# A change to a kernel

A Trainium2 kernel in raw Bass. Each change is traced through the code before it is run; then its result is given, and at the end why.

## The inputs

From the reference program:

~~~python
D_MODEL = 1024
BATCH = 1
SEQ = 512
DEPTH = 4
N_MIXERS = 3
N_HEADS = 16
HEAD_DIM = 64
Q_DIM = N_HEADS * HEAD_DIM
N_KV_HEADS = 4
GQA_GROUP = N_HEADS // N_KV_HEADS
WINDOW = 128
BLOCK = 128
GMLP_WIDTH = D_MODEL
GMLP_CHUNK = 128
GMLP_GROUPS = 8
GMLP_GROUP_DIM = GMLP_WIDTH // GMLP_GROUPS
KV_RANK = 128
IDX_HEADS = 8
IDX_DIM = 64
TOPK_MAX = 256
REL_BUCKETS = 32
REL_MAX_DIST = 128
D_FF = 2816
CONV_WIDTH = 3
EPS = 1e-6
SWA_IN = (N_HEADS + 2 * N_KV_HEADS) * HEAD_DIM
DSA_SPLITS = (Q_DIM, Q_DIM + KV_RANK, Q_DIM + KV_RANK + IDX_HEADS * IDX_DIM, Q_DIM + KV_RANK + IDX_HEADS * IDX_DIM + IDX_DIM)
DSA_IN = DSA_SPLITS[3] + IDX_HEADS
kernel_name = 'hybrid_swa_gmlp_dsa_convffn'
~~~

The reference program's inputs, by name, type and shape:

~~~text
x: float32 [1, 512, 1024]
rel_bias: float32 [32, 16]
l0_norm_pre_mix: float32 [1024]
l0_norm_post_mix: float32 [1024]
l0_attn_w_in: float32 [1024, 1536]
l0_attn_sinks: float32 [16]
l0_attn_w_out: float32 [1024, 1024]
l0_norm_pre_ffn: float32 [1024]
l0_norm_post_ffn: float32 [1024]
l0_ffn_w_up: float32 [1024, 5632]
l0_ffn_conv_w: float32 [3, 5632]
l0_ffn_conv_b: float32 [5632]
l0_ffn_w_down: float32 [2816, 1024]
l1_norm_pre_mix: float32 [1024]
l1_norm_post_mix: float32 [1024]
l1_gmlp_w_in: float32 [1024, 2048]
l1_gmlp_ln_g: float32 [1024]
l1_gmlp_ln_b: float32 [1024]
l1_gmlp_w_s: float32 [8, 128, 128]
l1_gmlp_b_s: float32 [8, 128]
l1_gmlp_w_out: float32 [1024, 1024]
l1_norm_pre_ffn: float32 [1024]
l1_norm_post_ffn: float32 [1024]
l1_ffn_w_up: float32 [1024, 5632]
l1_ffn_conv_w: float32 [3, 5632]
l1_ffn_conv_b: float32 [5632]
l1_ffn_w_down: float32 [2816, 1024]
l2_norm_pre_mix: float32 [1024]
l2_norm_post_mix: float32 [1024]
l2_dsa_w_in: float32 [1024, 1736]
l2_dsa_kv_norm: float32 [128]
l2_dsa_kidx_norm: float32 [64]
l2_dsa_w_uk: float32 [128, 16, 64]
l2_dsa_w_uv: float32 [128, 16, 64]
l2_dsa_w_out: float32 [1024, 1024]
l2_norm_pre_ffn: float32 [1024]
l2_norm_post_ffn: float32 [1024]
l2_ffn_w_up: float32 [1024, 5632]
l2_ffn_conv_w: float32 [3, 5632]
l2_ffn_conv_b: float32 [5632]
l2_ffn_w_down: float32 [2816, 1024]
l3_norm_pre_mix: float32 [1024]
l3_norm_post_mix: float32 [1024]
l3_attn_w_in: float32 [1024, 1536]
l3_attn_sinks: float32 [16]
l3_attn_w_out: float32 [1024, 1024]
l3_norm_pre_ffn: float32 [1024]
l3_norm_post_ffn: float32 [1024]
l3_ffn_w_up: float32 [1024, 5632]
l3_ffn_conv_w: float32 [3, 5632]
l3_ffn_conv_b: float32 [5632]
l3_ffn_w_down: float32 [2816, 1024]
~~~

## The kernel

This version passes the check below. Parts that the changes do not touch are left out, as marked.

~~~python
import math
from contextlib import ExitStack
import numpy as np
import concourse.bass as bass
from concourse import mybir
P = 128
D = 1024
SEQ = 512
DEPTH = 4
KT = D // P
TT = SEQ // P
HEADS = 16
HD = 64
# ... lines 14 to 20 left out
BUCKETS = 32
MAX_DIST = 128
EPS = 1e-6
RING = 4
RAW = 4
AHEAD = RING
KINDS = [i % 3 for i in range(DEPTH)]
IN_SLABS = {0: 12, 1: 16, 2: 16}
OUT_SLABS = D // P
UP_SLABS = 2 * FFT
LAYER_SLABS = [IN_SLABS[k] + OUT_SLABS + UP_SLABS + FFT for k in KINDS]
BASE = [sum(LAYER_SLABS[:i]) for i in range(DEPTH)]
# ... lines 33 to 39 left out
REV = 384
# ... lines 41 to 48 left out
def build(nc, slabs, x_in, gains, conv, sinks, rel_bias, onehot, wsT, ln_g, ln_b, b_s, kv_g, kidx_g, out):
# ... lines 50 to 53 left out
    bias_dram = nc.dram_tensor("bias_dram", [P, HEADS, 2 * P], f32, kind="Internal").ap()
    bias_rows = nc.dram_tensor("bias_rows", [HEADS, REV], f32, kind="Internal").ap()
    with ExitStack() as ctx:
        def sb(name, shape, dt=f32):
            return ctx.enter_context(nc.sbuf_tensor(name, shape, dt))
        def sem(name):
            return ctx.enter_context(nc.semaphore(name))
        raw = sb("raw", [P, RAW, D])
        w_hi = sb("w_hi", [P, RING, D], f32r)
        w_lo = sb("w_lo", [P, RING, D], f32r)
        x = sb("x", [P, TT, D])
        h_hi = sb("h_hi", [P, KT, SEQ], f32r)
        h_lo = sb("h_lo", [P, KT, SEQ], f32r)
# ... lines 67 to 72 left out
        work = sb("work", [P, 4, D])
        bias = sb("bias", [P, HEADS, 2 * P])
        g_post = sb("g_post", [P, D])
        g_pre = sb("g_pre", [P, D])
        conv_sb = sb("conv_sb", [P, DEPTH, UP_SLABS, 4])
        ident = sb("ident", [P, P])
        ident16 = sb("ident16", [P, P], bf16)
        sink_sb = sb("sink_sb", [P, 2, HEADS])
        nsink = sb("nsink", [P, 2, HEADS])
        kv_gain = sb("kv_gain", [P, P])
        kidx_gain = sb("kidx_gain", [P, HD])
        rb_sb = sb("rb_sb", [BUCKETS, HEADS])
        ss = sb("ss", [P, 16])
        ms = sb("ms", [P, 16])
        eps = sb("eps", [P, 1])
        rt = sb("rt", [P, 16])
        rinv = sb("rinv", [P, 16])
# ... lines 90 to 97 left out
        ps = ctx.enter_context(nc.psum_tensor("ps", [P, 8, SEQ], f32))
        raw_in = [sem(f"raw_in{r}") for r in range(RAW)]
        hi_made = sem("hi_made")
        lo_made = sem("lo_made")
        early_in = [sem(f"early_in{j}") for j in range(4)]
        early_hi = sem("early_hi")
        early_lo = sem("early_lo")
        w_used = sem("w_used")
        x_loaded = [sem(f"x_loaded{t}") for t in range(TT)]
        consts_in = sem("consts_in")
        rows_in = sem("rows_in")
        gains_in = sem("gains_in")
        layer_in = sem("layer_in")
        consts_made = sem("consts_made")
        rows_mm = sem("rows_mm")
        rows_sb = sem("rows_sb")
        rows_out = sem("rows_out")
        bias_in = sem("bias_in")
        bias_ready = sem("bias_ready")
        nsink_made = sem("nsink_made")
        m_done = sem("m_done")
        squared = sem("squared")
        post_rt = sem("post_rt")
# ... lines 121 to 126 stand in the diff
        xn_T = sem("xn_T")
        h_hi_made = sem("h_hi_made")
        h_made = sem("h_made")
        tap2 = sem("tap2")
        tap1 = sem("tap1")
        tap0 = sem("tap0")
        silu_done = sem("silu_done")
# ... lines 134 to 189 left out
        top_rep = sem("top_rep")
        mask_made = sem("mask_made")
        out_done = sem("out_done")
        K_AT, Q_AT, QI_AT, SC_AT, KI_AT = 8, 16, 0, 4, 7
        WS = act[:, 8:10, :].rearrange("p a (g t) -> p (a g) t", t=P)
        LNG = act[:, 10:12, :]
        LNB = act[:, 12:14, :]
# ... lines 197 to 207 stand in the diff
            EARLY_TILES[out_end] = (0, 8) if kind == 2 else (8, 16)
            if L + 1 < DEPTH:
                EARLY_TILES[out_end + UP_SLABS + FFT] = (0, 16)
        flat_act_r = act_r.rearrange("p a b -> p (a b)")
        early_raw = bias.rearrange("p h s -> p (h s)").rearrange("p (j d) -> p j d", j=EARLY)
        def passed(c):
            return sum(n <= c for n in EARLY_TILES)
        def early(c):
            return any(0 <= c - n < EARLY for n in EARLY_TILES)
        def made(c):
            return c + 1 - EARLY * passed(c)
        def early_made(c):
            n = max(b for b in EARLY_TILES if b <= c)
            return EARLY * (passed(n) - 1) + c - n + 1
# ... lines 222 to 238 left out
        def toks(t):
            return slice(t * P, (t + 1) * P)
# ... lines 241 to 249 left out
        def at_places(flat, start, d, i):
            first, second = ((t + 1) * P for t in at_tiles(d))
# ... lines 252 to 261 left out
        SW_SCORES, SW_PT, SW_Q, SW_OUT, SW_DEN = 0, 2, 4, 6, 7
# ... lines 263 to 271 left out
        def sw_probs_T(d, i):
            start = sum(2 * (width(t) + 1) for t in range(TT)) + D * (d % 2) + SEQ * i
# ... lines 274 to 276 left out
        def sw_outputs(c):
            if c < 2:
                return a_hi[:, c, :], a_lo[:, c, :]
            return h_hi[:, c - 2, :], h_lo[:, c - 2, :]
        block = ctx.enter_context(nc.Block())
        @block.sync
# ... lines 283 to 307 stand in the diff
            def ring_slabs(first, end):
                loops = (end - first) // RAW
                with sp.Fori(0, loops) as i:
                    for r in range(RAW):
                        ring(first + r, i)
                for c in range(first + RAW * loops, end):
                    ring(c)
            def early_slabs(n):
                sets = passed(n) - 1
                if sets:
                    sp.wait_ge(early_lo, EARLY * sets)
                for j in range(EARLY):
                    sp.dma_start(early_raw[:, j, :], slabs[n + j]).then_inc(early_in[j], 16)
            for L, kind in enumerate(KINDS):
                n1 = BASE[L] + IN_SLABS[kind] + OUT_SLABS
                n2 = n1 + UP_SLABS + FFT
                if kind == 1:
                    ring_slabs(BASE[L] + EARLY, n1 - RAW)
# ... lines 326 to 332 stand in the diff
                        sp.wait_ge(at_added, 2 * DOUBLES)
                    early_slabs(n1)
                if L + 1 < DEPTH:
                    ring_slabs(n1 + EARLY, n2 - RAW)
                    early_slabs(n2)
# ... lines 338 to 344 stand in the diff
            pool.memset(ident16[:, :], 0.0).then_inc(consts_made, 1)
            pool.memset(eps[:, :], EPS).then_inc(consts_made, 1)
            pool.wait_ge(consts_made, 3)
            for m in (ident, ident16):
                pool.affine_select(out=m[:, :], in_=m[:, :], compare_op=ALU.not_equal, fill=1.0, base=0,
                                   pattern=[[-1, P]], channel_multiplier=1).then_inc(consts_made, 1)
            def mask_bias(a, kind):
                pool.wait_ge(bias_in, 16 * (a + 1))
                cur = bias[:, :, P:2 * P]
                pool.affine_select(out=cur, in_=cur, compare_op=ALU.is_ge, fill=MASKED, base=0,
                                   pattern=[[0, HEADS], [-1, P]], channel_multiplier=1).then_inc(bias_ready, 1)
                prev = bias[:, :, 0:P]
                if kind == 0:
                    pool.wait_ge(bias_ready, BIAS_READY[a] - 1)
                    pool.affine_select(out=prev, in_=prev, compare_op=ALU.is_gt, fill=MASKED, base=0,
                                       pattern=[[0, HEADS], [1, P]], channel_multiplier=-1).then_inc(bias_ready, 1)
            def swa_probs(L):
# ... lines 362 to 369 left out
                for d in range(DOUBLES):
                    pool.wait_ge(sw_recip, DOUBLES * s + d + 1)
                    for b in tiles_of(d):
                        w = width(b)
                        probs = sw_scored(b)[:, :, 0:w]
                        pool.tensor_tensor(probs, probs, rden[:, b, :].unsqueeze(2).to_broadcast([P, 2, w]), ALU.mult)\
# ... lines 376 to 379 left out
            def at_probs(n):
                for d in range(DOUBLES):
                    pool.wait_ge(at_recip, d + 1)
                    for i, b in enumerate(at_tiles(d)):
                        j, probs = 2 * (d % 2) + i, at_scored(d, i)
                        pool.tensor_tensor(probs, probs, rden[:, j, :].unsqueeze(2).to_broadcast([P, 2, (b + 1) * P]),
                                           ALU.mult).then_inc(at_norm, 1)
# ... lines 387 to 399 stand in the diff
                    pool.affine_select(out=WS, in_=WS, compare_op=ALU.is_ge, fill=0.0, base=0,
                                       pattern=[[0, GROUPS], [1, P]], channel_multiplier=-1).then_inc(ws_masked, 1)
                elif kind == 0:
                    mask_bias(ATT[L], kind)
                if kind == 2:
                    split_lo(BASE[L] + EARLY, BASE[L] + 10)
                    for b in range(1, TT):
                        pool.wait_ge(isc_sum, 2 * (IDX_STEPS - TT + 1 + b))
                        last = act[:, SC_AT + b - 1, toks(b)]
# ... lines 409 to 411 left out
                    split_lo(BASE[L] + 10, BASE[L] + 19)
# ... lines 413 to 417 left out
        def _(sc):
            squares = [0]
            def split_hi(c, i=0):
                if isinstance(i, int) and c + 4 * i >= SLABS:
                    return
                sc.wait_ge(raw_in[c % RAW], 64 // RAW * i + 16 * (c // RAW + 1 - passed(c)))
                if made(c) > RING:
                    sc.wait_ge(w_used, 4 * i + (c - (RING + EARLY if early(c - RING) else RING) + 1))
                sc.activation(w_hi[:, c % RING, :], raw[:, c % RAW, :], ACT.Copy).then_inc(hi_made, 1)
            def split_early(c):
                n = max(b for b in EARLY_TILES if b <= c)
                sc.wait_ge(early_in[c - n], 16 * passed(n))
                sc.activation(weight(0, c), early_raw[:, c - n, :], ACT.Copy).then_inc(early_hi, 1)
            def root_table():
                sc.activation(rt[:, 15:16], eps[:, 0:1], ACT.Sqrt)
            def load_gains(k, post=True, pre=True):
                if k > 0 and post:
                    sc.wait_ge(xn_made, TT * k)
                    sc.dma_start(g_post[:, :], gains[2 * k - 1].partition_broadcast(P)).then_inc(gains_in, 16)
# ... lines 437 to 447 stand in the diff
                    if squares[0]:
                        sc.wait_ge(squared, squares[0])
                    sc.activation(places, source, ACT.Square, accum_out=ss[:, column:column + 1]).then_inc(squared, 1)
                    squares[0] += 1
                    sc.wait_ge(squared, squares[0])
                    sc.activation(rt[:, column:column + 1], ss[:, column:column + 1], ACT.Sqrt,
                                  bias=eps[:, 0:1], scale=1.0 / D).then_inc(done, 1)
                def root_post(t):
                    if t < TT - 1:
                        sc.wait_ge(m_done, (TT - 1) * (k - 1) + t + 1)
                    else:
                        sc.wait_ge(w_used, n)
                    root(two(work[:, 1, :]), ps[:, 2 * t:2 * t + 2, :], t, post_rt)
                def root_pre(t):
                    if post:
                        sc.wait_ge(x_new, TT * (k - 1) + t + 1)
                    else:
                        sc.wait_ge(x_loaded[t], 16)
                    root(work[:, 1, :], x[:, t, :], 4 + t, pre_rt)
                def hi(t):
                    sc.wait_ge(xn_T, TT * k + t + 1)
                    sc.activation(h_hi[:, :, toks(t)], ps[:, 2 * t:2 * t + 2, :].rearrange(
                        "p a (k t) -> p (a k) t", t=P), ACT.Copy).then_inc(h_hi_made, 1)
# ... lines 471 to 487 stand in the diff
                    if c < tiles - 4 and not (isinstance(i, int) and 4 * i + c < 2):
                        sc.wait_ge(w_used, 4 * i + (n0 + c - 1))
                    sc.wait_ge(consts_in, 16 * EXTRA)
                    sc.activation(input_places(c, tiles)[0], act[:, 4 * i + c, :], ACT.Copy).then_inc(a_hi_made, 1)
                if first:
                    a_part(0)
                    a_part(1)
                    return
                loops = (tiles - 5) // 4
                if loops:
                    with sc.Fori(0, loops) as i:
                        for j in range(4):
                            a_part(j + 2, i)
                            split_hi(n0 + j + AHEAD, i)
                for c in range(4 * loops, tiles - 6):
# ... lines 503 to 507 left out
                for j in range(2):
                    if n < SLABS:
                        sc.wait_ge(a_made, parts - tiles + 8 if j == 0 else parts)
# ... lines 511 to 514 left out
            def attention(L):
# ... lines 516 to 523 left out
                def exps(d):
                    for i in range(2):
                        j, scored = 2 * (d % 2) + i, at_scored(d, i)
                        sc.wait_ge(at_added, 2 * d + i + 1)
                        for e in range(2):
                            last = sc.activation(scored[:, e, :], scored[:, e, :], ACT.Exp, bias=negm[:, j, e:e + 1],
                                                 scale=-1.0, accum_out=den[:, j, e:e + 1])
                    last.then_inc(at_exp, 1)
                def a_part(c):
                    sc.wait_ge(at_o_ev, 2 * c + 2)
                    if c == 2:
                        sc.wait_ge(w_used, nw)
                    sc.activation(sw_outputs(c)[0], act[:, Q_AT + c, :], ACT.Copy).then_inc(a_hi_made, 1)
                for d in range(DOUBLES + AT_VALUES_LAG + 1):
# ... lines 538 to 541 left out
                    if d == 0:
                        sc.wait_ge(w_used, nw)
                        sc.activation(act[:, Q_AT + PAIRS - 1, :], ps[:, 7, :], ACT.Copy, scale=HD ** -0.5).then_inc(q_ev, 1)
                        split_hi(n + 15 + AHEAD)
                    if d == DOUBLES - 1:
                        sc.dma_start(g_pre[:, :], gains[4 * L + 2].partition_broadcast(P)).then_inc(gains_in, 16)
# ... lines 548 to 555 left out
            def swa_mix(L):
# ... lines 557 to 566 left out
                def exps(d):
                    sc.wait_ge(sw_sink, 2 * (D0 + d + 1))
                    for i, b in enumerate(tiles_of(d)):
                        w = width(b) + 1
                        sc.wait_ge(sw_added, 2 * (D0 + d) + i + 1)
                        for e in range(2):
                            places = sw_scored(b)[:, e, 0:w]
                            last = sc.activation(places, places, ACT.Exp, bias=negm[:, b, e:e + 1], scale=-1.0,
                                                 accum_out=ps[:, SW_DEN, 2 * b + e:2 * b + e + 1])
# ... lines 576 to 618 left out
            def dsa_in(L):
                n, a = BASE[L], ATT[L]
                sc.wait_ge(w_used, n + 2)
# ... lines 622 to 624 left out
                for t in range(TT):
                    last = sc.activation(work[:, 1, SEQ + HD * t:SEQ + HD * t + HD], pin[:, t, P:P + HD], ACT.Square,
                                         accum_out=ss[:, 12 + t:13 + t])
                last.then_inc(ix_ss, 1)
                sc.wait_ge(ix_ms, 1)
                sc.activation(rt[:, 8:16], ms[:, 8:16], ACT.Sqrt).then_inc(ix_rt, 1)
                split_hi(n + AHEAD)
                split_hi(n + 1 + AHEAD)
                def evac_qi(m):
                    sc.wait_ge(w_used, n + 2 + m + 1)
# ... lines 635 to 653 left out
                def evac_q(m, used):
                    sc.wait_ge(w_used, used)
                    sc.activation(act[:, Q_AT + m, :], ps[:, 4 + m % 4, :], ACT.Copy, scale=HD ** -0.5).then_inc(q_ev, 1)
                    split_hi(used - 1 + AHEAD)
                evac_q(0, n + 7)
                for o in range(16):
                    if o % 8 == 7:
                        sc.wait_ge(w_used, n + 7 + o // 8 + 1)
# ... lines 662 to 669 left out
            def ffn_up(L, n0):
                def pair(c, i=0):
                    par = c % 2
                    n = 4 * i + (n0 + 2 * c)
                    for e in range(2):
                        sc.wait_ge(w_used, n + e + 1)
                        if not e and not (isinstance(i, int) and i == 0):
                            sc.wait_ge(gated, 2 * i + (FFT * L + c - 1))
                        sc.wait_ge(consts_in, 16 * EXTRA)
                        t = 4 * i + (2 * c + e)
                        sc.activation(work[:, par, e * SEQ:(e + 1) * SEQ], ps[:, 2 * par + e, :], ACT.Identity,
                                      bias=conv_sb[:, L, t, 3:4], scale=conv_sb[:, L, t, 2:3]).then_inc(tap2, 1)
                    split_hi(n0 + 2 * c + AHEAD, i)
                    sc.wait_ge(tap0, 4 * i + (UP_SLABS * L + 2 * c + 1))
                    sc.activation(work[:, par, 0:SEQ], work[:, par, 0:SEQ], ACT.Silu).then_inc(silu_done, 1)
                    split_hi(n0 + 2 * c + 1 + AHEAD, i)
                for c in range(2):
                    pair(c)
                with sc.Fori(1, FFT // 2 - 1) as i:
                    for c in range(2):
                        pair(c, i)
# ... lines 691 to 700 stand in the diff
                if kind == 1:
                    sc.dma_start(WS, wsT).then_inc(layer_in, 16)
                    sc.dma_start(LNG, ln_g.rearrange("(a b) -> a b", a=2).partition_broadcast(P)).then_inc(layer_in, 16)
                    sc.dma_start(LNB, ln_b.rearrange("(a b) -> a b", a=2).partition_broadcast(P)).then_inc(layer_in, 16)
                    sc.dma_start(BS, b_s.partition_broadcast(P)).then_inc(layer_in, 16)
                    gmlp_in(L)
                    ready, r0 = mix_u, 0
                    down(n0 + IN_SLABS[kind], OUT_SLABS, ready, r0, first=True)
                else:
                    if L:
                        load_bias(L)
# ... lines 712 to 716 left out
                n1 = n0 + IN_SLABS[kind]
# ... lines 718 to 728 left out
        def _(ve):
            def split_lo(c, i=0):
                if isinstance(i, int) and c + 4 * i >= SLABS:
                    return
                if c in AFTER_POOL.values() and isinstance(i, int) and i == 0:
                    ve.wait_ge(lo_made, made(c) - 1)
                ve.wait_ge(hi_made, 4 * i + made(c))
                ve.tensor_tensor(w_lo[:, c % RING, :], raw[:, c % RAW, :], w_hi[:, c % RING, :].bitcast(f32),
                                 ALU.subtract).then_inc(lo_made, 1)
            def split_early(c):
                j = c - max(b for b in EARLY_TILES if b <= c)
                ve.wait_ge(early_hi, early_made(c))
                ve.tensor_tensor(weight(1, c), early_raw[:, j, :], weight(0, c).bitcast(f32),
                                 ALU.subtract).then_inc(early_lo, 1)
            def norms(k, n):
                post, pre = k > 0, k < 2 * DEPTH
                p0, q0 = TT * (k - 1), TT * k
                if k == 0:
                    ve.wait_ge(gains_in, 16)
                else:
                    ve.wait_ge(gains_in, 32 * k + (16 if pre else 0))
                def y(t):
                    ve.wait_ge(post_rt, p0 + t + 1)
                    ve.reciprocal(rinv[:, t:t + 1], rt[:, t:t + 1]).then_inc(post_r, 1)
                    if t > 0:
                        ve.wait_ge(x_new, p0 + t)
                    ve.wait_ge(post_r, p0 + t + 1)
                    ve.scalar_tensor_tensor(two(work[:, 0, :]), ps[:, 2 * t:2 * t + 2, :], rinv[:, t:t + 1],
                                            two(g_post[:, :]), ALU.mult, ALU.mult).then_inc(post_y, 1)
                def add(t):
                    ve.wait_ge(post_y, p0 + t + 1)
                    ve.tensor_tensor(x[:, t, :], x[:, t, :], work[:, 0, :], ALU.add).then_inc(x_new, 1)
                def norm(t):
                    ve.wait_ge(pre_rt, q0 + t + 1)
                    ve.reciprocal(rinv[:, 4 + t:5 + t], rt[:, 4 + t:5 + t]).then_inc(pre_r, 1)
                    if t >= 2:
                        ve.wait_ge(xn_T, q0 + t - 1)
                    ve.wait_ge(pre_r, q0 + t + 1)
                    ve.scalar_tensor_tensor(work[:, 2 + t % 2, :], x[:, t, :], rinv[:, 4 + t:5 + t], g_pre[:, :],
                                            ALU.mult, ALU.mult).then_inc(xn_made, 1)
                def lo(t):
# ... lines 770 to 784 stand in the diff
                    ve.wait_ge(a_hi_made, 4 * i + (a0 + c + 1))
                    ve.tensor_tensor(lo, act[:, 4 * i + c, :], hi.bitcast(f32), ALU.subtract).then_inc(a_made, 1)
                if first:
                    a_part(0)
                    a_part(1)
                    return
                loops = (tiles - 5) // 4
                if loops:
                    with ve.Fori(0, loops) as i:
                        for j in range(4):
                            a_part(j + 2, i)
                            split_lo(n0 + j + AHEAD, i)
                for c in range(4 * loops, tiles - 6):
                    a_part(c + 2)
                    split_lo(n0 + c + AHEAD)
# ... lines 800 to 807 left out
            def attention(L):
                n, a = BASE[L], ATT[L]
                nw = n + IN_SLABS[2]
                def scored(d, i):
# ... lines 812 to 817 left out
                    if tail:
                        for e in range(2):
                            h = 2 * m + e
                            ve.tensor_tensor_reduce(
                                places[:, e, 0:tail], ps[:, 2 * i + e, 0:tail], bias[:, h, 0:1].to_broadcast([P, tail]),
                                scale=-1.0, scalar=3.0e38, op0=ALU.add, op1=ALU.min,
                                accum_out=mx[:, j, e:e + 1]).then_inc(at_tail, 1)
                    for e in range(2):
# ... lines 826 to 828 left out
                        last = ve.tensor_tensor_reduce(
                            places[:, e, tail:w], ps[:, 2 * i + e, tail:w], bias[:, h, near - (w - tail):near],
                            scale=-1.0, scalar=mx[:, j, e:e + 1] if tail else 3.0e38, op0=ALU.add, op1=ALU.min,
                            accum_out=negm[:, j, e:e + 1])
                    last.then_inc(at_added, 1)
                def recip(d):
# ... lines 835 to 838 left out
                    ve.reciprocal(rden[:, j:j + 2, :], den[:, j:j + 2, :]).then_inc(at_recip, 1)
# ... lines 840 to 846 left out
                def evac_o(d):
                    tiles = slice(0, TT, 3) if d % 2 == 0 else slice(1, 3)
                    ve.wait_ge(at_values, d + 1)
                    ve.tensor_copy(act[:, Q_AT + d // 2, :].rearrange("p (t c) -> p t c", c=P)[:, tiles, :],
                                   ps[:, AT_OUT, :].rearrange("p (t c) -> p t c", c=P)[:, tiles, :]).then_inc(at_o_ev, 1)
                def a_part(c):
                    hi, lo = sw_outputs(c)
                    ve.wait_ge(a_hi_made, 30 * L + c + 1)
                    ve.tensor_tensor(lo, act[:, Q_AT + c, :], hi.bitcast(f32), ALU.subtract).then_inc(a_made, 1)
# ... lines 856 to 874 left out
            def swa_mix(L):
# ... lines 876 to 878 left out
                def scored(d):
# ... lines 880 to 882 left out
                    for i, b in enumerate(tiles_of(d)):
                        w = width(b)
                        for e in range(2):
                            h = 2 * (d // 2) + e
                            last = ve.tensor_tensor_reduce(
                                sw_scored(b)[:, e, 0:w], ps[:, SW_SCORES + e, 2 * P * i:2 * P * i + w],
                                bias[:, h, 2 * P - w:2 * P],
                                scale=-1.0, scalar=nsink[:, s, h:h + 1], op0=ALU.add, op1=ALU.min,
                                accum_out=negm[:, b, e:e + 1])
# ... lines 892 to 902 left out
                def evac_o(d):
                    cols = slice(2 * P * (d % 2), 2 * P * (d % 2 + 1))
                    ve.wait_ge(sw_values, D0 + d + 1)
                    ve.tensor_copy(act[:, d // 2, cols], ps[:, SW_OUT, cols]).then_inc(sw_o_ev, 1)
                def a_part(c):
                    hi, lo = sw_outputs(c)
# ... lines 909 to 991 left out
            def dsa_in(L):
# ... lines 993 to 1040 left out
                for b in range(1, TT):
                    ve.wait_ge(top_rep, (rounds - 1) * (TT - 1) + b)
                    ve.tensor_scalar(mask[:, b - 1, 0:(b + 1) * P], act[:, SC_AT + b - 1, 0:(b + 1) * P],
                                     0.5 * (FUTURE + TAKEN), MASKED, ALU.is_gt, ALU.mult).then_inc(mask_made, 1)
            def ffn_up(L, n0):
                def pair(c, i=0):
                    par = c % 2
                    u0 = 4 * i + (UP_SLABS * L + 2 * c)
                    for tap, done, before, sh in ((1, tap1, tap2, 1), (0, tap0, tap1, 2)):
                        for e in range(2):
# ... lines 1051 to 1053 left out
                            ve.scalar_tensor_tensor(y, ps[:, 2 * par + e, 0:SEQ - sh], conv_sb[:, L, t, tap:tap + 1], y,
                                                    ALU.mult, ALU.add).then_inc(done, 1)
# ... lines 1056 to 1058 left out
                    ve.tensor_tensor(act[:, 2 * i + c, :], work[:, par, 0:SEQ], work[:, par, SEQ:D],
                                     ALU.mult).then_inc(gated, 1)
# ... lines 1061 to 1070 left out
            ve.tensor_copy(act[0:HEADS, 1, 0:REV], ps[0:HEADS, 7, 0:REV]).then_inc(rows_sb, 1)
            norms(0, 0)
            for L, kind in enumerate(KINDS):
                n1 = BASE[L] + IN_SLABS[kind]
# ... lines 1075 to 1082 left out
                if kind == 1:
                    down(n1, OUT_SLABS, 30 * L)
# ... lines 1085 to 1089 left out
        def _(pe):
            def forward(c, i, bank, part=range(KT)):
                s = c % RING
                if part[0] == 0:
                    pe.wait_ge(lo_made, 4 * i + made(c))
                for k in part:
                    hi, lo = w_hi[:, s, k * P:(k + 1) * P], w_lo[:, s, k * P:(k + 1) * P]
                    pe.matmul(ps[:, bank, :], hi, h_hi[:, k, :], start=k == 0, stop=False)
                    pe.matmul(ps[:, bank, :], hi, h_lo[:, k, :], start=False, stop=False)
# ... lines 1099 to 1104 stand in the diff
                    hi, lo = (weight(part, n)[:, k * P:(k + 1) * P] for part in range(2))
                    o = ps[:, bank, two_tiles]
                    pe.matmul(o, hi, h_hi[:, k, two_tiles], start=k == 0, stop=False)
                    pe.matmul(o, hi, h_lo[:, k, two_tiles], start=False, stop=False)
                    last = pe.matmul(o, lo, h_hi[:, k, two_tiles], start=False, stop=k == KT - 1)
                if half:
                    last.then_inc(w_used, 1)
            def forward_pair_tile(n, bank, t):
                o = ps[:, bank + t // 2, 256 * (t % 2):256 * (t % 2) + 256]
                for k in range(KT):
                    hi, lo = h_hi[:, k, toks(t)], h_lo[:, k, toks(t)]
                    whi, wlo = (weight_pair(part, n)[:, :, k * P:(k + 1) * P] for part in range(2))
                    pe.matmul(o, hi, whi, start=k == 0, stop=False)
                    pe.matmul(o, hi, wlo, start=False, stop=False)
                    last = pe.matmul(o, lo, whi, start=False, stop=k == KT - 1)
                if t == TT - 1:
                    last.then_inc(w_used, 2)
            def forward_pair(n, bank):
                pe.wait_ge(lo_made, made(n + 1))
                for t in range(TT):
                    forward_pair_tile(n, bank, t)
            def transposes(k, t):
                pe.wait_ge(xn_made, TT * k + t + 1)
                for q in range(KT):
                    last = pe.transpose(ps[:, 2 * t + q // 4, (q % 4) * P:(q % 4 + 1) * P],
# ... lines 1130 to 1141 stand in the diff
                def arrived(c, i=0):
                    pe.wait_ge(a_made, 4 * i + (a0 + c + 1))
                    pe.wait_ge(lo_made, 4 * i + made(n0 + c))
                def tile(c, i=0):
                    arrived(c, i)
                    first = isinstance(i, int) and c + 4 * i == 0
                    for t in ([t for t in range(TT) if t not in free] + list(free) if first else range(TT)):
                        if first and t in free:
                            pe.wait_ge(*free[t])
                        last = block_of(c, i, t, first=first)
                    last.then_inc(w_used, 1)
                for c in range(4):
                    tile(c)
                loops = (tiles - 8) // 4
                if loops > 0:
                    with pe.Fori(1, 1 + loops) as i:
                        for c in range(4):
                            tile(c, i)
# ... lines 1160 to 1165 stand in the diff
                        last = block_of(c, 0, t)
                        if t == TT - 1:
                            last.then_inc(w_used, 1)
                        if c == tiles - 3 and t >= 2 and k < 2 * DEPTH:
                            transposes(k, t - 2)
                    if t < TT - 1:
                        last.then_inc(m_done, 1)
# ... lines 1173 to 1182 stand in the diff
                        elif half == 0:
                            pe.wait_ge(early_lo, early_made(need))
                        if kinds[g]:
                            forward_pair_tile(n + 2 * g, 2 * g, 2 * half + e)
                        else:
                            forward_half(n + 2 * g + e, 2 * g + e, half)
                if k == 0:
                    transposes(k, 0)
                    transposes(k, 1)
                    pe.wait_ge(rows_sb, 1)
                part(0, 0)
                part(1, 0)
                pe.wait_ge(h_made, TT * k + 4)
                part(0, 1)
                part(1, 1)
            def out_block(nw, c, t):
                s = (nw + c) % RING
                hi, lo = (part[:, toks(t)] for part in sw_outputs(c))
# ... lines 1201 to 1206 left out
            def out_arrived(L, nw, c):
                pe.wait_ge(a_made, 30 * L + c + 1)
                pe.wait_ge(lo_made, made(nw + c))
            def out_rest(L, nw, k):
                for t in range(TT):
                    for c in range(4, OUT_SLABS):
# ... lines 1213 to 1215 left out
                        if t == TT - 1:
                            last.then_inc(w_used, 1)
                        if c == OUT_SLABS - 3 and t >= 2:
                            transposes(k, t - 2)
                    if t < TT - 1:
                        last.then_inc(m_done, 1)
            def attention(L, k):
                n, a = BASE[L], ATT[L]
                nw = n + IN_SLABS[2]
                def scores(d):
# ... lines 1226 to 1230 left out
                    for i, b in enumerate(at_tiles(d)):
# ... lines 1232 to 1237 left out
                        for e in range(2):
                            rows = slice(HD * e, HD * e + HD)
# ... lines 1240 to 1290 left out
            def swa_mix(L, k):
# ... lines 1292 to 1294 left out
                def scores(d):
# ... lines 1296 to 1302 left out
                    for i, b in enumerate(tiles_of(d)):
                        t0, w = window(b)[0], width(b)
                        for e in range(2):
                            rows = slice(HD * e, HD * e + HD)
# ... lines 1307 to 1333 left out
                def block_of(c, t):
                    return out_block(nw, c, t)
# ... lines 1336 to 1399 left out
            def dsa_in(L):
# ... lines 1401 to 1409 left out
                for i in range(IDX_STEPS):
# ... lines 1411 to 1414 left out
                    for e in range(2):
                        rows = slice(HD * e, HD * e + HD)
# ... lines 1417 to 1427 left out
                for o in range(16):
                    slab, m = n + 7 + o // 8, o % 8
                    s = slab % RING
                    if m == 0:
                        pe.wait_ge(lo_made, made(slab))
# ... lines 1433 to 1435 left out
                    if o < 8:
                        cols = slice(m * P, (m + 1) * P)
                        parts = [(w_hi[:, s, cols], a_hi[:, 0, :]), (w_hi[:, s, cols], a_lo[:, 0, :]),
                                 (w_lo[:, s, cols], a_hi[:, 0, :])]
                    else:
                        cols = slice((m % 2) * SEQ, (m % 2 + 1) * SEQ)
# ... lines 1442 to 1445 left out
                    last.then_inc(w_used if m == 7 else kvp_mm, 1)
# ... lines 1447 to 1452 left out
            def ffn_up(L, n0):
                def pair(c, i=0):
                    par = c % 2
                    pe.wait_ge(tap0, 4 * i + (UP_SLABS * L + 2 * c - 2))
                    forward(n0 + 2 * c, i, 2 * par)
                    forward(n0 + 2 * c + 1, i, 2 * par + 1)
                with pe.Fori(1, FFT // 2) as i:
# ... lines 1460 to 1469 stand in the diff
                n2 = n1 + OUT_SLABS
                if kind == 0:
                    swa_mix(L, 2 * L + 1)
                elif kind == 1:
                    gmlp_in(L)
                    free = {2: (mix_b, GROUPS - 2), 3: (mix_b, GROUPS), 1: (u_ev, GROUPS)}
                    down(n1, OUT_SLABS, 30 * L, free, 2 * L + 1)
# ... lines 1477 to 1483 left out
                if L + 1 < DEPTH:
                    norms_and(2 * L + 2, BASE[L + 1], first_pairs[KINDS[L + 1]])
BIAS_READY = [2, 3, 5]
def lay_out(inputs):
# ... lines 1488 to 1494 left out
    for L, kind in enumerate(KINDS):
# ... lines 1496 to 1514 left out
    gains = []
    for L in range(DEPTH):
        gains += [get[f"l{L}_{n}"] for n in ("norm_pre_mix", "norm_post_mix", "norm_pre_ffn", "norm_post_ffn")]
    conv = []
    for L in range(DEPTH):
# ... lines 1520 to 1538 left out
~~~

## The check

Each version is built for the chip and then run in the instruction-level simulator with its race detector on. The run must end, and the outputs must be finite and agree with the reference within bounds. A version can fail by a data race, a semaphore race, a deadlock, NaN or inf, wrong values, a read of memory that it has not written, or a refusal by the build. The simulator fills memory that was never written with NaN and refuses most reads of bytes that still belong to an earlier tile.

## Change 1, to the kernel above

~~~diff
--- before.py
+++ after.py
@@ -121,6 +121,8 @@
         post_r = sem("post_r")
         post_y = sem("post_y")
         x_new = sem("x_new")
+        tail_ms = sem("tail_ms")
+        tail_z = sem("tail_z")
         pre_rt = sem("pre_rt")
         pre_r = sem("pre_r")
         xn_made = sem("xn_made")
@@ -197,11 +199,12 @@
         BS = act[:, 14:16, :].rearrange("p a (g t) -> p (a g) t", t=P)
         U_AT = 16
         EXTRA = 5
-        AFTER_POOL = {0: AHEAD}
+        AFTER_POOL = {}
         for L in ATT:
             if KINDS[L] == 2:
                 AFTER_POOL[BASE[L]] = BASE[L] + 20
         EARLY = 4
+        SQUARES = TT + 2 * TT * (2 * DEPTH - 1) + TT - 1
         EARLY_TILES = {}
         for L, (b, kind) in enumerate(zip(BASE, KINDS)):
             out_end = b + IN_SLABS[kind] + OUT_SLABS
@@ -283,25 +286,12 @@
         def _(sp):
             def load_x(t):
                 sp.dma_start(x[:, t, :], x_in[0, toks(t), :]).then_inc(x_loaded[t], 16)
-            sp.dma_start(rb_sb[:, :], rel_bias).then_inc(rows_in, 16)
-            sp.dma_start(act[0:BUCKETS, 0, 0:REV], onehot).then_inc(rows_in, 16)
             load_x(0)
             load_x(1)
-            sp.dma_start(g_pre[:, :], gains[0].partition_broadcast(P)).then_inc(gains_in, 16)
             for r in range(RAW):
                 sp.dma_start(raw[:, r, :], slabs[r]).then_inc(raw_in[r], 16)
-                if r + 2 < TT:
-                    load_x(r + 2)
-            sp.wait_ge(rows_sb, 1)
-            sp.dma_start(bias_rows, act[0:HEADS, 1, 0:REV]).then_inc(rows_out, 16)
-            sp.dma_start(conv_sb[:, :, :, :], conv).then_inc(consts_in, 16)
-            for s in range(2):
-                sp.dma_start(sink_sb[:, s, :], sinks[s].partition_broadcast(P)).then_inc(consts_in, 16)
-            sp.dma_start(kv_gain[:, :], kv_g.partition_broadcast(P)).then_inc(consts_in, 16)
-            sp.dma_start(kidx_gain[:, :], kidx_g.partition_broadcast(P)).then_inc(consts_in, 16)
-            sp.wait_ge(rows_out, 16)
-            rows = bass.AP(bias_rows.tensor, P - 1, [[REV, HEADS], [-1, P], [1, 2 * P]])
-            sp.dma_start(bias_dram.rearrange("q h s -> h q s"), rows).then_inc(rows_out, 16)
+            load_x(2)
+            load_x(3)
             def ring(c, i=0):
                 sp.wait_ge(lo_made, 4 * i + (made(c) - RAW))
                 sp.dma_start(raw[:, c % RAW, :], slabs[4 * i + c]).then_inc(raw_in[c % RAW], 16)
@@ -326,7 +316,16 @@
                     early_slabs(n1)
                     ring_slabs(n1 - RAW, n1)
                 else:
-                    ring_slabs(BASE[L] + EARLY, n1)
+                    if L == 0:
+                        ring_slabs(EARLY, EARLY + RAW)
+                        sp.wait_ge(rows_out, 32)
+                        sp.dma_start(bias[:, :, :], bias_dram).then_inc(bias_in, 16)
+                        for s in range(2):
+                            sp.dma_start(sink_sb[:, s, :], sinks[s].partition_broadcast(P)).then_inc(consts_in, 16)
+                        sp.dma_start(conv_sb[:, :, :, :], conv).then_inc(consts_in, 16)
+                        sp.dma_start(kv_gain[:, :], kv_g.partition_broadcast(P)).then_inc(consts_in, 16)
+                        sp.dma_start(kidx_gain[:, :], kidx_g.partition_broadcast(P)).then_inc(consts_in, 16)
+                    ring_slabs(BASE[L] + EARLY + (RAW if L == 0 else 0), n1)
                     if kind == 0:
                         sp.wait_ge(sw_added, 2 * DOUBLES * (ATT[L] // 2 + 1))
                     else:
@@ -338,7 +337,9 @@
                     ring_slabs(n2 - RAW, n2)
                 else:
                     ring_slabs(n1 + EARLY, n2)
-            sp.wait_ge(out_done, 16 * TT)
+            sp.wait_ge(x_new, TT * 2 * DEPTH + 1)
+            sp.dma_start(out[0, toks(TT - 1), SEQ:D], x[:, TT - 1, SEQ:D]).then_inc(out_done, 16)
+            sp.wait_ge(out_done, 16 * (TT + 1))
         @block.gpsimd
         def _(pool):
             pool.memset(ident[:, :], 0.0).then_inc(consts_made, 1)
@@ -387,13 +388,11 @@
                     if d == 1:
                         split_lo(n + 19, AFTER_POOL[n])
             def split_lo(n, end):
-                if n > 0:
-                    pool.wait_ge(lo_made, made(n) - 1)
+                pool.wait_ge(lo_made, made(n) - 1)
                 for c in range(n, end):
                     pool.wait_ge(hi_made, made(c))
                     pool.tensor_tensor(w_lo[:, c % RING, :], raw[:, c % RAW, :], w_hi[:, c % RING, :].bitcast(f32),
                                        ALU.subtract).then_inc(lo_made, 1)
-            split_lo(0, AFTER_POOL[0])
             for L, kind in enumerate(KINDS):
                 if kind == 1:
                     pool.wait_ge(layer_in, 64)
@@ -437,11 +436,12 @@
                 if k < 2 * DEPTH and pre:
                     sc.dma_start(g_pre[:, :], gains[2 * k].partition_broadcast(P)).then_inc(gains_in, 16)
             def load_bias(L):
-                if L == 0:
-                    sc.wait_ge(rows_out, 32)
-                else:
-                    sc.wait_ge(early_lo, EARLY * passed(BASE[L]))
+                sc.wait_ge(early_lo, EARLY * passed(BASE[L]))
                 sc.dma_start(bias[:, :, :], bias_dram).then_inc(bias_in, 16)
+            def spread_rows():
+                sc.wait_ge(rows_out, 16)
+                rows = bass.AP(bias_rows.tensor, P - 1, [[REV, HEADS], [-1, P], [1, 2 * P]])
+                sc.dma_start(bias_dram.rearrange("q h s -> h q s"), rows).then_inc(rows_out, 16)
             def norms(k, n):
                 post, pre = k > 0, k < 2 * DEPTH
                 def root(places, source, column, done):
@@ -471,17 +471,40 @@
                 def store(t):
                     sc.wait_ge(x_new, TT * (k - 1) + t + 1)
                     sc.dma_start(out[0, toks(t), :], x[:, t, :]).then_inc(out_done, 16)
+                def last_tile():
+                    t = TT - 1
+                    for half in range(2):
+                        if half == 0:
+                            sc.wait_ge(m_done, (TT - 1) * (k - 1) + TT)
+                        else:
+                            sc.wait_ge(w_used, n)
+                        sc.wait_ge(squared, squares[0])
+                        sc.activation(work[:, 1, half * SEQ:(half + 1) * SEQ], ps[:, 2 * t + half, :], ACT.Square,
+                                      accum_out=ss[:, t + 4 * half:t + 4 * half + 1]).then_inc(squared, 1)
+                        squares[0] += 1
+                    sc.wait_ge(squared, squares[0])
+                    sc.wait_ge(tail_ms, 1)
+                    sc.activation(rt[:, t:t + 1], ss[:, t + 4:t + 5], ACT.Sqrt, bias=ms[:, t:t + 1], scale=1.0 / D)\
+                      .then_inc(post_rt, 1)
+                    sc.wait_ge(x_new, TT * k)
+                    sc.dma_start(out[0, toks(t), 0:SEQ], x[:, t, 0:SEQ]).then_inc(out_done, 16)
                 if not post:
-                    order = (root_pre, 0), (root_pre, 1), (split_hi, n), (hi, 0), (split_hi, n + 1), (hi, 1), \
-                            (root_pre, 2), (split_hi, n + 2), (root_pre, 3), (hi, 2), (split_hi, n + 3), (hi, 3)
+                    order = (root_pre, 0), (root_pre, 1), (split_hi, n), (hi, 0), (hi, 1), (split_hi, n + 1), \
+                            (split_hi, n + 2), (split_hi, n + 3), (root_pre, 2), (root_pre, 3), (hi, 2), (hi, 3)
                 elif pre:
                     order = (root_post, 0), (root_pre, 0), (root_post, 1), (hi, 0), (root_pre, 1), \
                             (root_post, 2), (hi, 1), (root_pre, 2), (root_post, 3), (hi, 2), (root_pre, 3), (hi, 3)
                 else:
-                    order = (root_post, 0), (root_post, 1), (store, 0), (root_post, 2), (store, 1), (root_post, 3), \
-                            (store, 2), (store, 3)
+                    order = (root_post, 0), (root_post, 1), (store, 0), (root_post, 2), (store, 1), (store, 2)
                 for stage, number in order:
                     stage(number)
+                    if k == 0 and stage is root_pre and number == 1:
+                        sc.wait_ge(rows_sb, 1)
+                        sc.dma_start(bias_rows, act[0:HEADS, 1, 0:REV]).then_inc(rows_out, 16)
+                    if k == 0 and stage is split_hi and number == n + 3:
+                        spread_rows()
+                if not pre:
+                    last_tile()
             def down(n0, tiles, ready, r0, parts=0, first=False):
                 def a_part(c, i=0):
                     sc.wait_ge(ready, 4 * i + (r0 + c + 1))
@@ -691,10 +714,12 @@
                 pair(0, FFT // 2 - 1)
                 down(n0 + UP_SLABS, FFT, gated, FFT * L, first=True)
                 pair(1, FFT // 2 - 1)
+            sc.dma_start(rb_sb[:, :], rel_bias).then_inc(rows_in, 16)
+            sc.dma_start(act[0:BUCKETS, 0, 0:REV], onehot).then_inc(rows_in, 16)
+            sc.dma_start(g_pre[:, :], gains[0].partition_broadcast(P)).then_inc(gains_in, 16)
             sc.wait_ge(consts_made, 5)
             sc.activation(rt[:, 15:16], eps[:, 0:1], ACT.Sqrt)
             norms(0, 0)
-            load_bias(0)
             load_gains(1)
             for L, kind in enumerate(KINDS):
                 n0 = BASE[L]
@@ -770,15 +795,35 @@
                     ve.wait_ge(h_hi_made, q0 + t + 1)
                     ve.tensor_tensor(h_lo[:, :, toks(t)], ps[:, 2 * t:2 * t + 2, :].rearrange(
                         "p a (k t) -> p (a k) t", t=P), h_hi[:, :, toks(t)].bitcast(f32), ALU.subtract).then_inc(h_made, 1)
+                def last_tile():
+                    t = TT - 1
+                    ve.wait_ge(squared, SQUARES + 1)
+                    ve.tensor_scalar(ms[:, t:t + 1], ss[:, t:t + 1], 1.0 / D, EPS, ALU.mult, ALU.add).then_inc(tail_ms, 1)
+                    ve.wait_ge(x_new, p0 + t)
+                    for half in range(2):
+                        ve.wait_ge(squared, SQUARES + 1 + half)
+                        cols = slice(half * SEQ, (half + 1) * SEQ)
+                        ve.tensor_tensor(work[:, 0, cols], ps[:, 2 * t + half, :], g_post[:, cols], ALU.mult).then_inc(tail_z, 1)
+                    ve.wait_ge(post_rt, p0 + t + 1)
+                    ve.reciprocal(rinv[:, t:t + 1], rt[:, t:t + 1]).then_inc(post_r, 1)
+                    ve.wait_ge(post_r, p0 + t + 1)
+                    for half in range(2):
+                        ve.wait_ge(tail_z, half + 1)
+                        cols = slice(half * SEQ, (half + 1) * SEQ)
+                        ve.scalar_tensor_tensor(x[:, t, cols], work[:, 0, cols], rinv[:, t:t + 1], x[:, t, cols],
+                                                ALU.mult, ALU.add).then_inc(x_new, 1)
                 if not post:
-                    order = (norm, 0), (norm, 1), (lo, 0), (lo, 1), (norm, 2), (norm, 3), (lo, 2), (lo, 3)
+                    order = (norm, 0), (norm, 1), (split_lo, n), (lo, 0), (lo, 1), (split_lo, n + 1), (split_lo, n + 2), \
+                            (split_lo, n + 3), (norm, 2), (norm, 3), (lo, 2), (lo, 3)
                 elif pre:
                     order = (y, 0), (add, 0), (norm, 0), (y, 1), (add, 1), (lo, 0), (norm, 1), \
                             (y, 2), (add, 2), (lo, 1), (norm, 2), (y, 3), (add, 3), (lo, 2), (norm, 3), (lo, 3)
                 else:
-                    order = [(stage, t) for t in range(TT) for stage in (y, add)]
+                    order = [(stage, t) for t in range(TT - 1) for stage in (y, add)]
                 for stage, t in order:
                     stage(t)
+                if not pre:
+                    last_tile()
             def down(n0, tiles, a0, first=False):
                 def a_part(c, i=0):
                     hi, lo = input_places(c, tiles)
@@ -1099,6 +1144,20 @@
                     last = pe.matmul(ps[:, bank, :], lo, h_hi[:, k, :], start=False, stop=k == KT - 1)
                 if part[-1] == KT - 1:
                     last.then_inc(w_used, 1)
+            def first_half(bank):
+                two_tiles = slice(0, 2 * P)
+                o = ps[:, bank, two_tiles]
+                pe.wait_ge(hi_made, 1)
+                pe.wait_ge(h_made, 1)
+                pe.wait_ge(h_hi_made, 2)
+                for k in range(KT):
+                    pe.matmul(o, w_hi[:, 0, k * P:(k + 1) * P], h_hi[:, k, two_tiles], start=k == 0, stop=False)
+                pe.wait_ge(lo_made, 1)
+                for k in range(KT):
+                    pe.matmul(o, w_lo[:, 0, k * P:(k + 1) * P], h_hi[:, k, two_tiles], start=False, stop=False)
+                pe.wait_ge(h_made, 2)
+                for k in range(KT):
+                    pe.matmul(o, w_hi[:, 0, k * P:(k + 1) * P], h_lo[:, k, two_tiles], start=False, stop=k == KT - 1)
             def forward_half(n, bank, half):
                 two_tiles = slice(half * 2 * P, (half + 1) * 2 * P)
                 for k in range(KT):
@@ -1130,12 +1189,12 @@
                                         work[:, 2 + t % 2, q * P:(q + 1) * P], ident[:, :])
                 last.then_inc(xn_T, 1)
             def down(n0, tiles, a0, free, k):
-                def block_of(c, i, t, first=False):
+                def block_of(c, i, t, first=False, halves=range(2)):
                     s = (n0 + c) % RING
                     hi, lo = (part[:, toks(t)] for part in input_places(c, tiles))
                     for a, w, begin, end in ((hi, w_hi, first, False), (hi, w_lo, False, False),
                                              (lo, w_hi, False, c == tiles - 1)):
-                        for half in range(2):
+                        for half in halves:
                             last = pe.matmul(ps[:, 2 * t + half, :], a, w[:, s, half * SEQ:(half + 1) * SEQ],
                                              start=begin, stop=end)
                     return last
@@ -1160,6 +1219,15 @@
                 for c in range(4 + 4 * loops, tiles - 4):
                     tile(c)
                 for t in range(TT):
+                    if t == TT - 1 and k == 2 * DEPTH:
+                        for half in range(2):
+                            for c in range(tiles - 4, tiles):
+                                last = block_of(c, 0, t, halves=(half,))
+                                if half == 1:
+                                    last.then_inc(w_used, 1)
+                            if half == 0:
+                                last.then_inc(m_done, 1)
+                        break
                     for c in range(tiles - 4, tiles):
                         if t == 0:
                             arrived(c)
@@ -1173,10 +1241,16 @@
             def norms_and(k, n, kinds):
                 def part(g, half):
                     for e in range(2):
+                        if k == 0 and g == half == e == 0:
+                            first_half(0)
+                            continue
                         if g == half == 0:
                             pe.wait_ge(h_made, TT * k + (1 if kinds[0] and e == 0 else 2))
-                        if half == 0 and e == 1:
+                        if half == 0 and e == 1 and k > 0:
                             transposes(k, 2 + g)
+                        if half == 0 and e == 1 and k == 0 and g == 1:
+                            transposes(k, 2)
+                            transposes(k, 3)
                         need = n + 2 * g + (1 if e or kinds[g] else 0)
                         if half == 0 and n == 0:
                             pe.wait_ge(lo_made, made(need))
@@ -1460,10 +1534,15 @@
                     for c in range(2):
                         pair(c, i)
             first_pairs = {0: (False, True), 1: (True, True), 2: (True, False)}
+            def turn(times):
+                for _ in range(times):
+                    pe.matmul(ps[:, 5, 0:P], ident16[:, :], ident16[:, :], start=True, stop=True)
+            pe.wait_ge(consts_made, 5)
+            turn(12)
             pe.wait_ge(rows_in, 32)
             pe.matmul(ps[0:HEADS, 7, 0:REV], rb_sb[:, :], act[0:BUCKETS, 0, 0:REV], start=True, stop=True)\
               .then_inc(rows_mm, 1)
-            pe.wait_ge(consts_made, 5)
+            turn(36)
             norms_and(0, 0, first_pairs[KINDS[0]])
             for L, kind in enumerate(KINDS):
                 n1 = BASE[L] + IN_SLABS[kind]
~~~

### Trace

1. Hunks in order.
- Two semaphores, `tail_ms` and `tail_z`.
- `AFTER_POOL` loses key 0; `SQUARES` is added.
- Sync prologue: `rb_sb`, one-hot, `g_pre`, `bias_rows`, `bias_dram` and constant DMAs leave; raw slabs 0 to 3 now precede `load_x(2)`, `load_x(3)`.
- Sync, layer 0: ring slabs 4 to 7, then the bias load and five constant DMAs, then slabs 8 to 19.
- Sync end: half-tile store, `out_done` target 80.
- Pool: slabs 0 to 3 are no longer split there.
- Scalar: `load_bias` without its L == 0 arm, `spread_rows`, `last_tile`, new k == 0 order, three opening DMAs.
- Vector: `last_tile`, splits 0 to 3 inside `norms(0, 0)`.
- PE: `first_half` (bank 0), last tile by halves (banks 6, 7), transposes 2 moved, `turn` (bank 5).

2. Opening counts. `rows_in` gets 32 from two Scalar DMAs, and PE waits 32. `gains_in` gets 16 from the third; Vector waits 16. The next `gains_in` increment for `g_post` comes after `sc.wait_ge(xn_made, TT * k)`, so that first wait has only one source.

3. `turn`. Does it read `ident16` before it is made? `pe.wait_ge(consts_made, 5)` now stands before `turn(12)`, and Pool's three memsets and two selects give 5. It writes `ps[:, 5, 0:P]`; the Vector copy of that time reads bank 7. Bank 5 is next written by `transposes(0, 2)` on the same engine, and the Trainium skill's tensor engine page states that matmuls start and complete in program order. Every `turn` matmul has start and stop, so no group stays open.

4. The rows chain. Vector copies bank 7 into `act[0:HEADS, 1, 0:REV]` and raises `rows_sb`. Scalar, after `root_pre(1)`, waits `rows_sb` 1 and issues `bias_rows` (`rows_out` 16). After `split_hi(3)`, `spread_rows` waits 16 and raises it to 32. Sync waits 32 before reading `bias_dram`. Could a later write to `act` slot 1 overtake the DMA that reads it? Scalar has waited 16 before `hi(2)`, and Vector passes `lo(2)` only after that, so both reach layer 0's input stage ordered behind it.

5. Splits 0 to 3. Scalar order: root 0, root 1, split 0, hi 0, hi 1, splits 1, 2, 3, spread, root 2, root 3, hi 2, hi 3. Vector: norm 0, norm 1, split 0, lo 0, lo 1, splits 1 to 3, norm 2, norm 3, lo 2, lo 3. Vector `split_lo(0)` waits `hi_made` 1, which follows `raw_in[0]`. For c = 4 the extra wait in `split_lo` goes with the removed key; Vector made 0 to 3 itself, so `lo_made` has one writer there. Pool's now unconditional wait concerns only n > 0 in the printed calls.

6. PE, k = 0, kinds (False, True). Transposes 0 and 1 fill banks 0 to 3 and raise `xn_T` to 2; then `rows_sb`. `first_half(0)` overwrites bank 0. Is bank 0 still being read? `pe.wait_ge(h_made, 1)` means `lo(0)` is done, and that waited for `hi(0)`; both readers of banks 0 and 1 are finished. `h_hi_made` 2 covers token columns 0 to 255 of `h_hi`; `lo_made` 1 covers `w_lo` slot 0; `h_made` 2 covers `h_lo`. Start is set at k == 0 of the first loop only, stop at k == 7 of the last: the same three products.

7. Rest of that stage. e = 1 waits `h_made` 2 and `lo_made` 2 and writes bank 1. Group 1, e = 0 waits `lo_made` 4 and writes bank 2, free since `lo(1)`. Group 1, e = 1 runs transposes 2 and 3, needing `xn_made` 3 and 4. Is there a cycle? `norm(2)` waits `pre_rt` 3 and `xn_T` 1, `norm(3)` waits `xn_T` 2; both counts come from transposes 0 and 1. Root 2 waits behind split 3 and the row DMAs, none of which needs a later PE step. Bank 7 is safe behind `rows_sb`. Then `h_made` 4 opens the second halves. `forward_half(0, 0, 1)` clears written-bits of bank 0, but the first half has finished and the data stays. `first_half` raises no `w_used`; the second half still raises it once.

8. Sync, layer 0. `ring_slabs(4, 8)` runs one Fori trip: waits `lo_made` 1, 2, 3, 4. All four come from Vector inside `norms(0, 0)`, before norm 2. Then `rows_out` 32. Slabs 8 to 19 take three trips, together with the first the old four. Constants: two sinks, conv, two gains are 5 × 16 = 80 = `16 * EXTRA`. Could a consumer wait on `consts_in` ahead of what sync needs? Vector goes from the rows copy straight into `norms(0, 0)`, Scalar reaches its layers after its own, and Pool no longer supplies slabs 0 to 3. Before the rows copy, the old sync also withheld the constants until `rows_sb`. The line that makes `nsink` is left out, so its exact count is unseen.

9. Bias. Sync's load gives `bias_in` 16 for attention 0. The first `early_slabs` into the same bytes follows `sp.wait_ge(sw_added, ...)`, hence after Vector's reads, which themselves follow the masked load. Scalar's later loads wait `early_lo`, so the increments are ordered.

10. PE tail, k = 8. `m_done` stands at 21 before; t = 0 to 2 bring 24, half 0 brings 25. Scalar waits `(TT - 1) * (k - 1) + TT` = 21 + 4 = 25. Half 0 completes all four slabs in bank 6; half 1 then does bank 7 and raises `w_used` four times, as before. `break` skips only the last trip's old body. Scalar and Vector touch bank 6 while PE writes bank 7. The PSUM page of the Trainium skill confines collisions to one bank and quadrant, so this overlap is clear.

11. `SQUARES`: 4 roots at k = 0, 8 for each of k = 1 to 7, 3 at k = 8: 4 + 56 + 3 = 63. Formula: 4 + 2·4·7 + 3 = 63. Half 0 brings `squared` to 64, half 1 to 65. Vector's `ms` waits 64, and its bank 6 read too; its bank 7 read waits 65. So Scalar's square and Vector's multiply never share a bank at one time. Printed increments of `squared` are only these.

12. Tail values. `ms[:, 3]` = ss3/D + EPS; Scalar waits `tail_ms` 1 and takes sqrt(ss7/D + ms): the full mean plus EPS. `ss` column 7 was last read at k = 7. `post_rt` goes 31 to 32 and Vector waits p0 + 4 = 32; `post_r` likewise. `work[:, 0]` is overwritten after `x_new` 31, so `add(2)` has read it. The Vector page warns that same-engine order does not cover read-after-write; `post_r` and `tail_z` waits cover `rinv` and `work`. The one PSUM operand per multiply is legal.

13. Stores. `x_new` rises 31, 32, 33. Scalar stores columns 0 to 511 at `TT * k` = 32; sync stores the rest at `4 * 8 + 1` = 33. The first DMA and the second Vector write cover disjoint columns. `out_done`: three whole tiles and two halves, 5 × 16 = 80, the final wait. `store(2)` before `last_tile` needs 31, which Vector raises without any tail step.

14. Weighing. No fault is found. The riskiest new access is `first_half` overwriting bank 0 while the later `lo(1)` is still in progress; `pe.wait_ge(h_made, 1)` closes it, since `lo(1)` reads banks 2 and 3. Remaining doubt lies in unseen lines that might use `consts_in`, `squared` or `AFTER_POOL[0]`. The forecast is that the version will pass.

Verdict before the run: it passes the check (chance of passing: 88 in 100).

### Result

The version passed the check. It also gave the right result on a Trainium2 chip.

## Why change 1 passed

A near version failed with a data race:

~~~text
PsumBankConflict: PSUM bank conflict (core 0): PE WRITE(ps) and the earlier DVE READ(ps) both use PSUM bank 0, partitions 0-31, and nothing orders them: the earlier instruction is DVE instruction #7 and engine PE is only synchronized with DVE instructions through #5.
Prior Instruction I-3531 : DVE TensorTensor wait:S[h_hi_made]>=1 out=[dt.float32r@h_lo_set:[[4096, 128], [512, 8], [1, 128]]] in=[dt.float32@ps_set:[[4096, 128], [1, 1024]], dt.float32@h_hi_set:[[4096, 128], [512, 8], [1, 128]]] op=AluOpType.subtract  update:S[h_made]++1
[cut]
~~~

From that version to this one:

~~~diff
--- before.py
+++ after.py
@@ -1149,4 +1149,5 @@
                 o = ps[:, bank, two_tiles]
                 pe.wait_ge(hi_made, 1)
+                pe.wait_ge(h_made, 1)
                 pe.wait_ge(h_hi_made, 2)
                 for k in range(KT):
~~~

The easiest place to break was bank 0 in `first_half(0)`. `transposes(0, 0)` puts tile 0 in banks 0 and 1; Scalar's `hi(0)` and then Vector's `lo(0)` read both. `first_half` starts its products before `h_lo` is complete and writes bank 0 again with `start=k == 0`.

The deciding rule is the skill's PSUM page: two engines must be kept apart on one bank and quadrant. `pe.wait_ge(h_made, 1)` does so, because `lo(0)` raises `h_made` on completion. `pe.wait_ge(h_hi_made, 2)` cannot: it counts Scalar's copies, while `lo(0)` itself starts only at `h_hi_made` 1.

The near version lacks exactly that `h_made` line. Its message names a PE write to bank 0 against a Vector subtract that waits `h_hi_made` 1, reads 1024 fp32 words and raises `h_made`: `lo(0)`. PE was synchronized with Vector only through #5, likely `norm(1)`, whose `xn_made` the second transpose awaits. The later `pe.wait_ge(h_made, 2)` stands after the first writes.

Before the change, `pe.wait_ge(h_made, TT * k + (1 if kinds[0] and e == 0 else 2))` covered this write; the new `continue` skips it. The near version was not run on a chip; the passing one was, with the right result.

The trace in hindsight. The forecast was right. Step 6 decided it: it took `h_made` 1 as the end of `lo(0)`, so both readers of banks 0 and 1 are done, and step 14 named that access as the riskiest. The near version fails at this access. Recounted, 63 squares, 25 for `m_done`, 33 for `x_new` and 80 for `out_done` agree with the code. Steps 8 and 14 left open the unseen lines for `nsink`, `consts_in`, `squared` and `AFTER_POOL[0]`; the pass settles these for the simulator, and the chip run gave the right result.

To carry over. When a new PE path skips an old wait and reuses a PSUM bank, list every engine that reads the bank's former contents and find a wait that covers the last reader; a count that Scalar raises without having waited for Vector's read does not show that Vector has finished.
